# A change to a kernel

A Trainium2 kernel in Tile. Each change is traced through the code before it is run; then its result is given, and at the end why.

## The inputs

From the reference program:

~~~python
D_MODEL = 2048
BATCH = 1
SEQ = 256
DEPTH = 1
HEAD_DIM = 128
N_ATTN_HEADS = 8
ATTN_W = N_ATTN_HEADS * HEAD_DIM
DILATED_PATTERNS = ((128, 1), (512, 4), (2048, 16))
BAND_BLOCK = 128
N_GLA_HEADS = 4
GLA_DK = 128
GLA_DV = 256
GLA_KW = N_GLA_HEADS * GLA_DK
GLA_VW = N_GLA_HEADS * GLA_DV
GLA_GATE_RANK = 16
GLA_TAU = 16.0
GLA_CHUNK = 64
MIX_COLS = 3 * ATTN_W + 2 * GLA_KW + 2 * GLA_VW + GLA_GATE_RANK
N_MEM = 256
N_XATTN_HEADS = 4
XATTN_W = N_XATTN_HEADS * HEAD_DIM
D_FF = 5632
ROPE_THETA = 10000.0
EPS = 1e-6
NEG = -1e30
kernel_name = "hybrid_dilated_gla_macaron_layer"
_drawn_inputs = setup_inputs
def setup_inputs(seed: int = 0) -> dict:
    key = jax.random.key(seed)
    ks = iter(jax.random.split(key, 32))
    L = DEPTH
    def w(shape, fan_in):
        return jax.random.normal(next(ks), shape, jnp.float32) * (fan_in ** -0.5)
    def gain(shape):
        return 1.0 + 0.02 * jax.random.normal(next(ks), shape, jnp.float32)
    return {
        "x": jax.random.normal(next(ks), (BATCH, SEQ, D_MODEL), jnp.float32),
        "mem": jax.random.normal(next(ks), (BATCH, N_MEM, D_MODEL), jnp.float32),
        "ffn1_norm": gain((L, D_MODEL)),
        "ffn1_w_gate": w((L, D_MODEL, D_FF), D_MODEL),
        "ffn1_w_up": w((L, D_MODEL, D_FF), D_MODEL),
        "ffn1_w_down": w((L, D_FF, D_MODEL), D_FF),
        "mix_norm": gain((L, D_MODEL)),
        "w_in": w((L, D_MODEL, MIX_COLS), D_MODEL),
        "attn_q_norm": gain((L, HEAD_DIM)),
        "attn_k_norm": gain((L, HEAD_DIM)),
        "gla_w_gate2": w((L, GLA_GATE_RANK, GLA_KW), GLA_GATE_RANK),
        "gla_b_gate2": 0.01 * jax.random.normal(next(ks), (L, GLA_KW), jnp.float32),
        "gla_out_norm": gain((L, GLA_DV)),
        "w_out": w((L, ATTN_W + GLA_VW, D_MODEL), ATTN_W + GLA_VW),
        "xattn_norm": gain((L, D_MODEL)),
        "mem_norm": gain((L, D_MODEL)),
        "xattn_w_q": w((L, D_MODEL, XATTN_W), D_MODEL),
        "xattn_w_k": w((L, D_MODEL, XATTN_W), D_MODEL),
        "xattn_w_v": w((L, D_MODEL, XATTN_W), D_MODEL),
        "xattn_q_norm": gain((L, HEAD_DIM)),
        "xattn_k_norm": gain((L, HEAD_DIM)),
        "xattn_w_o": w((L, XATTN_W, D_MODEL), XATTN_W),
        "ffn2_norm": gain((L, D_MODEL)),
        "ffn2_w_gate": w((L, D_MODEL, D_FF), D_MODEL),
        "ffn2_w_up": w((L, D_MODEL, D_FF), D_MODEL),
        "ffn2_w_down": w((L, D_FF, D_MODEL), D_FF),
    }
def setup_inputs(seed=0):
    import zlib
    import numpy as np
    out = dict(_drawn_inputs(seed))
    spreads = {}
    factors = {'ffn1_norm': 5.372,
     'mix_norm': 3.38,
     'attn_q_norm': 8.0,
     'attn_k_norm': 8.0,
     'gla_b_gate2': 8.0,
     'gla_out_norm': 7.755,
     'xattn_norm': 8.0,
     'mem_norm': 8.0,
     'xattn_q_norm': 8.0,
     'xattn_k_norm': 8.0,
     'ffn2_norm': 7.815}
    for name, (base, spread) in spreads.items():
        noise = np.random.default_rng([zlib.crc32(name.encode()), seed]).standard_normal(out[name].shape)
        drawn = base * np.exp(spread * noise) if base else spread * noise
        out[name] = __import__('jax').numpy.asarray(drawn.astype(out[name].dtype))
    for name, factor in factors.items():
        out[name] = (out[name] * factor).astype(out[name].dtype)
    return out
~~~

## The kernel

This version passes the check below. Parts that the changes do not touch are left out, as marked.

~~~python
from contextlib import ExitStack
import concourse.bass as bass
import concourse.tile as tile
from concourse import mybir
from concourse.masks import make_identity
from concourse._compat import with_exitstack
F32 = mybir.dt.float32
F32R = mybir.dt.float32r
U32 = mybir.dt.uint32
AF = mybir.ActivationFunctionType
ALU = mybir.AluOpType
AX = mybir.AxisListType
PSUM = bass.MemoryType.PSUM
P = 128
S = 256
TT = S // P
D = 2048
NC = D // 512
FF = 5632
NF = FF // 512
EPS = 1e-6
NEG = 1e30
HD = 128
CH = 64
WPRI = 200
WARM = 10
PR0 = 10
PR1 = 9
ATT = 4
XK = 7
MEML = 3
SCD = 1
SCI = 1
ROPE = 8
XPRI = 170
MEM0 = 2
MEMS = 3
UB = 36
SB = 6
FRAW = 3
FWB = 3
PARTS = ((0, 1, 2, 3), (4, 5, 6, 7), (8, 9, 10))
@with_exitstack
def layer_kernel(ctx: ExitStack, tc: tile.TileContext, A: dict, out: bass.AP):
    nc = tc.nc
    V, SC, G, PE, SY = nc.vector, nc.scalar, nc.gpsimd, nc.tensor, nc.sync
    con = ctx.enter_context(tc.tile_pool(name="con", bufs=1))
    wp = ctx.enter_context(tc.tile_pool(name="wp", bufs=3))
    ws = ctx.enter_context(tc.tile_pool(name="ws", bufs=FWB))
    sp = ctx.enter_context(tc.tile_pool(name="sp", bufs=SB))
    st = ctx.enter_context(tc.tile_pool(name="st", bufs=16))
    pa = ctx.enter_context(tc.tile_pool(name="pa", bufs=4, space=PSUM))
    pm = ctx.enter_context(tc.tile_pool(name="pm", bufs=4, space=PSUM))
    phase = {}
    def open_phase(name, half_step):
        phase.update(half_step=half_step, loads=0,
                     pool=tc.alloc_tile_pool(name=name, bufs=1, reuse_waits="tile"))
    def close_phase():
        phase["pool"].release()
    def U(shape, dt, name):
        return phase["pool"].tile(shape, dt, tag="u", name=name, bufs=UB)
    def FT(tag, bufs, shape, dt, name):
        return phase["pool"].tile(shape, dt, tag=tag, name=name, bufs=bufs)
    def W2(shape, name, dt=F32):
        return sp.tile(shape, dt, tag="w", name=name)
    def ST(n, name):
        return st.tile([P, n], F32, tag="st", name=name)
    def PM(shape, name):
        return pm.tile(shape, F32, tag="ps", name=name)
    pend = []
    def later(n, fn):
        pend.append([n, fn])
    def tick():
        due = []
        for e in pend:
            e[0] -= 1
            if e[0] <= 0:
                due.append(e)
        for e in due:
            pend.remove(e)
            e[1]()
    gain = con.tile([P, 82], F32, name="gain")
    xload, wload = [], []
    open_phase("half1", True)
    with tc.high_priority(100000):
        SY.dma_start(gain, A["gains"])
        for g in range(3):
            raw = wp.tile([P, 4, 512], F32, tag="raw", name="raw")
            wload.append(raw)
            step = 2 if g else 1
            xr = FT("h", 8, [P, 4, S], F32, "xr")
            xload.append(xr)
            for k in range(0, 4, step):
                SY.dma_start(xr[:, k:k + step], A["xT"][g, :, k:k + step])
                SY.dma_start(raw[:, k:k + step], A["ffn1_w_gate"][0, g, :, k:k + step])
    xs = [con.tile([P, TT, 512], F32, name=f"x{c}") for c in range(NC)]
    def load(W, c, g):
        if wload:
            return wload.pop(0)
        kn, n = W.shape[-2:]
        with tc.high_priority(WPRI):
            phase["loads"] += 1
            if phase["half_step"] and phase["loads"] % 2:
                raw = FT("raw", FRAW, [P, kn, n], F32, "raw")
            else:
                raw = wp.tile([P, kn, n], F32, tag="raw", name="raw")
            SY.dma_start(raw, W[c, g])
        return raw
    def split(wh, wl, src):
        SC.copy(wh, src)
        V.tensor_sub(wl, src, wh.bitcast(F32))
    def split_tiles(kn, n):
        return tuple(ws.tile([P, kn, n], F32R, tag=x, name=x) for x in ("wh", "wl"))
    def wgroup(W, c, g, fine=None):
        raw = load(W, c, g)
        n = W.shape[-1]
        kn = W.shape[-2]
        with tc.high_priority(WPRI):
            wh, wl = split_tiles(kn, n)
            for i in range(kn if fine else 1):
                d = slice(i, i + 1) if fine else slice(0, kn)
                if fine:
                    fine(i)
                split(wh[:, d], wl[:, d], raw[:, d])
        ks = [(kn * g + kk, wh[:, kk], wl[:, kk]) for kk in range(kn)]
        yield ks[:kn // 2]
        yield ks[kn // 2:]
    def mm3(acc, lhs, half, first, last, ts=range(TT), seeded=False):
        for t in ts:
            for i, (k, wh, wl) in enumerate(half):
                lh, ll = lhs(k, t)
                PE.matmul(acc[t], lh, wh, start=first and i == 0, stop=False, skip_group_check=seeded)
                PE.matmul(acc[t], lh, wl, start=False, stop=False, skip_group_check=seeded)
                PE.matmul(acc[t], ll, wh, start=False, stop=last and i == len(half) - 1, skip_group_check=seeded)
    def sums_of(ga, gb, put):
        (ah, al), (bh, bl) = ga, gb
        fa, fb = (FT("h", 8, [P, 4, S], F32, n) for n in ("fa", "fb"))
        V.tensor_add(fa, ah.bitcast(F32), al.bitcast(F32))
        V.tensor_add(fb, bh.bitcast(F32), bl.bitcast(F32))
        t0, t1 = slice(0, P), slice(P, S)
        sa, sb = (FT("h", 8, [P, 2, 4, P], F32, n) for n in ("sa", "sb"))
        V.tensor_sub(sa[:, 0], fa[:, :, t1], fb[:, :, t1])
        V.tensor_sub(sa[:, 1], sa[:, 0], fa[:, :, t0])
        V.tensor_sub(sb[:, 0], fa[:, :, t0], fa[:, :, t1])
        V.tensor_add(sb[:, 1], fb[:, :, t0], sa[:, 1])
        for i, x in enumerate((sa, sb)):
            split(*put(i), x)
    def product(acc, lhs, w, start):
        wh, wl = w
        first = start
        for i, j, w in ((0, 0, wh), (1, 0, wh), (0, 1, wl)):
            for k in range(4):
                PE.matmul(acc, lhs(k)[i], w[:, k], start=first, stop=j == 1 and k == 3, skip_group_check=not start)
                first = False
        tick()
    def strassen(Wl, cl, Wr, cr, lhs, ab, sums, groups):
        a, b = ab
        ral, rar = load(Wl, cl, a), load(Wr, cr, a)
        rbr, rbl = load(Wr, cr, b), load(Wl, cl, b)
        def parts(src):
            with tc.high_priority(WPRI):
                wh, wl = split_tiles(4, 512)
                split(wh, wl, src)
            return wh, wl
        def add(dst, x, y):
            with tc.high_priority(WPRI):
                V.tensor_add(dst, x, y)
        def accumulate(dst, x):
            with tc.high_priority(WPRI):
                G.dma_start(dst, x, accum_op=ALU.add)
        def of(g, t):
            return lambda k: lhs(4 * g + k, t)
        def s_(i):
            return lambda k: tuple(x[:, i, k] for x in sums)
        x, y = PM([P, 512], "x"), PM([P, 512], "y")
        c0l, c0r, c1r = (pa.tile([P, 512], F32, tag="acc", name="acc") for _ in range(3))
        product(x, of(a, 0), parts(ral), True)
        with tc.high_priority(WPRI):
            SC.copy(c0l, x)
        add(ral, ral, rar)
        accumulate(rar, rbr)
        product(y, s_(0), parts(ral), True)
        with tc.high_priority(WPRI):
            ys = W2([P, 512], "ys")
            SC.copy(ys, y)
        add(ral, ral, rbr)
        product(x, s_(1), parts(ral), False)
        with tc.high_priority(WPRI):
            V.tensor_sub(c0r, ys, x)
        product(c0l, of(b, 0), parts(rbl), False)
        accumulate(ral, rbl)
        product(x, s_(2), parts(rar), False)
        with tc.high_priority(WPRI):
            V.tensor_sub(c1r, ys, x)
        product(c0r, s_(3), parts(rbr), False)
        accs = ((c0l, x), (c0r, c1r))
        for i, g in enumerate(groups):
            for acc, W, c in zip(accs, (Wl, Wr), (cl, cr)):
                for h, half in enumerate(wgroup(W, c, g)):
                    mm3(acc, lhs, half, False, i == len(groups) - 1 and h == 1, seeded=True)
                    tick()
                if i == 0 and W is Wl and c == cl:
                    product(x, of(b, 1), parts(ral), False)
        return accs
    def proj(W, c, lhs, groups, fine=None, last=False):
        n = W.shape[-1]
        acc = [pa.tile([P, n], F32, tag="acc", name="acc") for _ in range(TT)]
        groups = list(groups)
        for i, g in enumerate(groups):
            if fine and i:
                fine(4 * i)
            if last and i == len(groups) - 1:
                both = [w for half in wgroup(W, c, g) for w in half]
                for t in range(TT):
                    mm3(acc, lhs, both, i == 0, True, (t,))
                break
            for h, half in enumerate(wgroup(W, c, g, fine if i == 0 else None)):
                mm3(acc, lhs, half, i == 0 and h == 0, i == len(groups) - 1 and h == 1)
                tick()
        return acc
    def split_from_psum(hi, lo, ps):
        SC.copy(hi, ps)
        V.tensor_sub(lo, ps, hi.bitcast(F32))
    xT = {}
    def xtiles(c):
        hi = con.tile([P, 4, S], F32R, name=f"xTh{c}", tag=f"xTh{c}")
        lo = con.tile([P, 4, S], F32R, name=f"xTl{c}", tag=f"xTl{c}")
        xT[c] = (hi, lo)
        return hi, lo
    def packed_load(src, k0, n):
        xr = U([P, n, S], F32, "xr")
        SY.dma_start(xr, src[k0 // 4, :, k0 % 4:k0 % 4 + n])
        return xr
    def packed(xr, k0, n, hi, lo, g0):
        if n == 1:
            SC.activation(xr[:, 0], xr[:, 0], AF.Copy, scale=gain[:, g0 + k0:g0 + k0 + 1])
        else:
            G.tensor_tensor(xr, xr, gain[:, g0 + k0:g0 + k0 + n].unsqueeze(2).broadcast_to([P, n, S]), op=ALU.mult)
        SC.copy(hi, xr)
        V.tensor_sub(lo, xr, hi.bitcast(F32))
    def sumsq(c, src, ss):
        for t in range(TT):
            junk = W2([P, 512], "junk")
            SC.activation(junk, src[:, t], AF.Square, accum_out=ss[:, t, c:c + 1])
    def norm_chunk(c, src, g0, ss):
        sumsq(c, src, ss)
        def turn():
            hi, lo = xtiles(c)
            for t in range(TT):
                tp = PM([P, 4, P], "tp")
                for j in range(4):
                    PE.transpose(tp[:, j], src[:, t, j * P:(j + 1) * P], ident)
                xg = W2([P, 4, P], "xg")
                V.tensor_tensor(xg, tp, gain[:, g0 + 4 * c:g0 + 4 * c + 4].unsqueeze(2).broadcast_to([P, 4, P]),
                                op=ALU.mult)
                sl = slice(t * P, (t + 1) * P)
                SC.copy(hi[:, :, sl], xg)
                V.tensor_sub(lo[:, :, sl], xg, hi[:, :, sl].bitcast(F32))
        later(1, turn)
    def lhs_x(k, t):
        hi, lo = xT[k // 4]
        sl = slice(t * P, (t + 1) * P)
        return hi[:, k % 4, sl], lo[:, k % 4, sl]
    def rpow(dst, src):
        G.tensor_tensor(dst, src, mhalf[:, :src.shape[1]], op=ALU.pow)
    def rstd_of(ss, name):
        tot = ST(TT, name + "t")
        V.tensor_reduce(tot, ss, axis=AX.X, op=ALU.add)
        ms = ST(TT, name + "m")
        V.tensor_scalar(ms, tot, 1.0 / D, EPS, op0=ALU.mult, op1=ALU.add)
        r = con.tile([P, TT], F32, name=name)
        rpow(r, ms)
        return r
    def new_ss(name):
        return con.tile([P, TT, NC], F32, name=name)
    def ffn(pre, r, after, fine=None, last=False):
        wg, wu, wd = (A[f"{pre}_w_{n}"] for n in ("gate", "up", "down"))
        hT = {}
        def turn(f, hs):
            hi, lo = (FT("h", 8, [P, 4, S], F32R, n) for n in ("hTh", "hTl"))
            for t in range(TT):
                tp = PM([P, 4, P], "tp")
                for j in range(4):
                    PE.transpose(tp[:, j], hs[t][:, j * P:(j + 1) * P], ident)
                sl = slice(t * P, (t + 1) * P)
                split_from_psum(hi[:, :, sl], lo[:, :, sl], tp)
            hT[f] = (hi, lo)
        def lhs_h(k, t):
            sl = slice(t * P, (t + 1) * P)
            return tuple(p[:, k % 4, sl] for p in hT[k // 4])
        sums = None
        for part in PARTS:
            for f in part:
                if sums is None:
                    gate = proj(wg, f, lhs_x, range(4), fine)
                    if callable(r):
                        r = r()
                else:
                    gate, upv = strassen(wg, f, wu, f, lhs_x, (0, 1), sums, (2, 3))
                sg = []
                with tc.high_priority(WPRI):
                    for t in range(TT):
                        s = W2([P, 512], "sg")
                        SC.activation(s, gate[t], AF.Silu, scale=r[:, t:t + 1])
                        sg.append(s)
                if sums is None:
                    sums = tuple(FT(n, 1, [P, 4, 4, P], F32R, n) for n in ("sh", "sl"))
                    sums_of(xT[0], xT[1], lambda i: tuple(p[:, 2 * i:2 * i + 2] for p in sums))
                    upv = proj(wu, f, lhs_x, range(4))
                hs = []
                with tc.high_priority(WPRI):
                    for t in range(TT):
                        h = W2([P, 512], "h")
                        V.scalar_tensor_tensor(h, upv[t], r[:, t:t + 1], sg[t], op0=ALU.mult, op1=ALU.mult)
                        hs.append(h)
                later(2, lambda f=f, hs=hs: turn(f, hs))
            end = part is PARTS[-1]
            for c in range(NC):
                acc = proj(wd, c, lhs_h, part, last=last and end and c == NC - 1)
                for t in range(TT):
                    V.scalar_tensor_tensor(xs[c][:, t], acc[t], 0.5, xs[c][:, t], op0=ALU.mult, op1=ALU.add)
                if end:
                    after(c)
    def head_scale(acc, r, r2, t, scale_in, sign, name):
        sq = W2([P, 4, HD], "sq")
        SC.activation(sq, acc.rearrange("p (h d) -> p h d", d=HD), AF.Square)
        ss = ST(4, name + "s")
        V.tensor_reduce(ss, sq, axis=AX.X, op=ALU.add)
        ms = ST(4, name + "m")
        a, b = (1.0, HD * EPS) if scale_in else (1.0 / HD, EPS)
        V.tensor_scalar(ms, ss, r2[:, t:t + 1], None, op0=ALU.mult)
        V.tensor_scalar(ms, ms, a, b, op0=ALU.mult, op1=ALU.add)
        rs = ST(4, name + "r")
        rpow(rs, ms)
        f = ST(4, name + "f")
        V.tensor_scalar(f, rs, r[:, t:t + 1], sign, op0=ALU.mult, op1=ALU.mult)
        return f
    def squared(r, name):
        r2 = con.tile([P, TT], F32, name=name)
        V.tensor_mul(r2, r, r)
        return r2
    mhalf = con.tile([P, P], F32, name="mhalf")
# ... lines 343 to 347 left out
        PE.matmul(wps, mhalf, mhalf, start=True, stop=True)
    ident = con.tile([P, P], F32, name="ident")
    make_identity(nc, ident)
    def first(k):
        if k < 4:
            if k == 0:
# ... lines 354 to 358 left out
        else:
            with tc.high_priority(WPRI):
                hi, lo = xtiles(k // 4)
                if xload:
                    xr = xload.pop(0)
                else:
                    xr = FT("h", 8, [P, 4, S], F32, "xr")
                    SY.dma_start(xr, A["xT"][k // 4])
                for j in (0, 2):
                    packed(xr[:, j:j + 2], k + j, 2, hi[:, j:j + 2], lo[:, j:j + 2], 0)
    def load_x():
        ss1 = new_ss("ss1")
        for c in range(NC):
            with tc.high_priority(XPRI - 34 * c):
                SY.dma_start(xs[c], A["x"][0, :, c * 512:(c + 1) * 512].rearrange("(t p) d -> p t d", p=P))
            sumsq(c, xs[c], ss1)
        return rstd_of(ss1, "r1")
    ss2 = new_ss("ss2")
    ffn("ffn1", load_x, lambda c: norm_chunk(c, xs[c], 16, ss2), fine=first)
    r2 = rstd_of(ss2, "r2")
    close_phase()
    open_phase("middle", False)
    win = A["w_in"]
    r2sq = squared(r2, "r2sq")
    rq = con.tile([P, TT], F32, name="rq")
    V.tensor_scalar(rq, r2, float(HD) ** -0.5, None, op0=ALU.mult)
    graw = U([P, 16, 16], F32, "graw")
    SY.dma_start(graw, A["w_rank"])
    ghl = U([P, 16, 32], F32R, "ghl")
    SC.copy(ghl[:, :, 0:16], graw)
    V.tensor_sub(ghl[:, :, 16:32], graw, ghl[:, :, 0:16].bitcast(F32))
    wg2 = U([33, 512], F32, "wg2")
    SY.dma_start(wg2, A["w_rank2"])
    glrT = U([33, S], F32, "glrT")
    G.memset(glrT[32:33, :], 1.0)
    keep = U([P, P], F32, "keep")
    G.memset(keep, 1.0)
    G.memset(keep.rearrange("p (c j) -> p c j", j=CH)[:, :, 0:1], 0.0)
    hm = con.tile([P, 2], F32, name="hm")
    G.memset(hm, 0.0)
    G.memset(hm[0:CH, 0:1], 1.0)
    G.memset(hm[CH:P, 1:2], 1.0)
    cm = U([P, P], U32, "cm")
    SY.dma_start(cm, A["c_chunk"])
    gon = U([P, 256], F32, "gon")
    SY.dma_start(gon, A["gla_out_norm"][0].partition_broadcast(P))
    cnt = U([P, 384], F32, "cnt")
    SY.dma_start(cnt, A["c_count"])
    off = U([P, 384], F32, "off")
    SY.dma_start(off, A["c_mask"])
    def per_t(name):
        return [U([P, 4, P], F32, name) for _ in range(TT)]
    eb, enb, edec = per_t("eb"), per_t("enb"), per_t("edec")
    qeT, keT, kdT = per_t("qeT"), per_t("keT"), per_t("kdT")
    def gated(which, c):
        acc = proj(win, c, lhs_x, range(4))
        sc_ = []
        for t in range(TT):
            qs = U([P, 512], F32, "qs")
            SC.activation(qs, acc[t], AF.Copy, scale=(rq if which == "q" else r2)[:, t:t + 1])
            sc_.append(qs)
        def turn():
            for t in range(TT):
                tp = PM([P, 4, P], "tp")
                for j in range(4):
                    PE.transpose(tp[:, j], sc_[t][:, j * P:(j + 1) * P], ident)
                if which == "q":
                    V.tensor_mul(qeT[t], tp, eb[t])
                else:
                    V.tensor_mul(keT[t], tp, enb[t])
                    V.tensor_mul(kdT[t], tp, edec[t])
        return turn
    q_turn = gated("q", 6)
    r2b = con.tile([P, TT, 32], F32, name="r2b")
    V.tensor_copy(r2b, r2.unsqueeze(2).broadcast_to([P, TT, 32]))
    gps = PM([32, S], "gps")
    for k in range(16):
        hi, lo = xT[k // 4]
        PE.matmul(gps, ghl[:, k], hi[:, k % 4], start=(k == 0), stop=False)
        PE.matmul(gps, ghl[:, k], lo[:, k % 4], start=False, stop=(k == 15))
    rps = PM([32, S], "rps")
    for t in range(TT):
        PE.matmul(rps[:, t * P:(t + 1) * P], r2b[:, t], ident, start=True, stop=True)
    rrow = W2([32, S], "rrow")
    SC.copy(rrow, rps)
    V.tensor_mul(glrT[0:32, :], gps, rrow)
    def decays():
        zps, lzs = [], []
        for t in range(TT):
            zp = PM([P, 4, P], "zp")
            for h in range(4):
                PE.matmul(zp[:, h], wg2[:, h * P:(h + 1) * P], glrT[:, t * P:(t + 1) * P], start=True, stop=True)
            zps.append(zp)
        for t in range(TT):
            lz = U([P, 4, P], F32, "lz")
            SC.activation(lz, zps[t], AF.Abs)
            lzs.append(lz)
        for t in range(TT):
            SC.activation(lzs[t], lzs[t], AF.Exp, scale=-1.0)
        for t in range(TT):
            SC.activation(lzs[t], lzs[t], AF.Ln, bias=1.0)
        for t in range(TT):
            la = U([P, 4, P], F32, "la")
            V.scalar_tensor_tensor(la, zps[t], 0.0, lzs[t], op0=ALU.min, op1=ALU.subtract)
            cb = U([P, 4, P], F32, "cb")
            for h in range(4):
                V.tensor_tensor_scan(cb[:, h], keep, la[:, h], 0.0, op0=ALU.mult, op1=ALU.add)
            cb4 = cb.rearrange("p h (c j) -> p (h c) j", j=CH)
            bd = U([P, 8, CH], F32, "bd")
            V.tensor_tensor(bd, cb4[:, :, CH - 1:CH].broadcast_to([P, 8, CH]), cb4, op=ALU.subtract)
            SC.activation(eb[t], cb, AF.Exp, scale=1.0 / 16.0)
            SC.activation(enb[t], cb, AF.Exp, scale=-1.0 / 16.0)
            SC.activation(edec[t].rearrange("p h (c j) -> p (h c) j", j=CH), bd, AF.Exp, scale=1.0 / 16.0)
    later(1, decays)
    later(7, q_turn)
    k_turn = gated("k", 7)
    kd = []
    def kd_turn():
        for t in range(TT):
            tp = PM([P, 4, P], "tp")
            for j in range(4):
                PE.transpose(tp[:, j], kdT[t][:, j], ident)
            for c in range(2 if t == 0 else 1):
                k_ = U([P, 4, P], F32, "kd")
                SC.activation(k_, tp, AF.Copy, scale=hm[:, c:c + 1])
                kd.append(k_)
    at = per_t("at")
    for t in range(TT):
        G.memset(at[t], 0.0)
    def gated_scores():
        for t in range(TT):
            ap = PM([P, 4, P], "ap")
            for h in range(4):
                PE.matmul(ap[:, h], keT[t][:, h], qeT[t][:, h], start=True, stop=True)
            V.copy_predicated(at[t], cm.unsqueeze(1).broadcast_to([P, 4, P]), ap)
    later(1, k_turn)
    later(3, gated_scores)
    later(4, kd_turn)
    vg = [[U([P, 512], F32, "vg") for _ in range(TT)] for _ in range(2)]
    og = [[U([P, 512], F32, "og") for _ in range(TT)] for _ in range(2)]
    sts = {}
    orr = {}
    def states(p2):
        for c in range(3):
            t, j = c // 2, c % 2
            dsp = PM([P, 2, 256], "dsp")
            for hh in range(2):
                PE.matmul(dsp[:, hh], kd[c][:, 2 * p2 + hh], vg[p2][t][:, hh * 256:hh * 256 + 256], start=True, stop=True)
            sh = U([P, 2, 256], F32, "sh")
            if c == 0:
                SC.copy(sh, dsp)
            else:
                for hh in range(2):
                    V.scalar_tensor_tensor(sh[:, hh], sts[p2, c - 1][:, hh],
                                           eb[t][:, 2 * p2 + hh, j * CH + CH - 1:j * CH + CH], dsp[:, hh],
                                           op0=ALU.mult, op1=ALU.add)
            sts[p2, c] = sh
    def outputs(p2):
        oss = ST(4, "oss")
        for t in range(TT):
            op = PM([P, 2, 256], "op")
            for hh in range(2):
                h = 2 * p2 + hh
                PE.matmul(op[:, hh], at[t][:, h], vg[p2][t][:, hh * 256:hh * 256 + 256], start=True, stop=True)
                for c in (2 * t, 2 * t + 1):
                    if c:
                        rows = slice((c % 2) * CH, (c % 2) * CH + CH)
                        PE.matmul(op[rows, hh], qeT[t][:, h, rows], sts[p2, c - 1][:, hh], start=False,
                                  stop=False, skip_group_check=True)
            SC.copy(og[p2][t], op.rearrange("p a b -> p (a b)"))
            for hh in range(2):
                junk = W2([P, 256], "junk")
                SC.activation(junk, og[p2][t][:, hh * 256:hh * 256 + 256], AF.Square,
                              accum_out=oss[:, 2 * t + hh:2 * t + hh + 1])
        om = ST(4, "om")
        V.tensor_scalar(om, oss, 1.0 / 256, EPS, op0=ALU.mult, op1=ALU.add)
        rr = con.tile([P, 4], F32, name=f"orr{p2}")
        rpow(rr, om)
        orr[p2] = rr
    for p2 in range(2):
        acc = proj(win, 8 + p2, lhs_x, range(4))
        for t in range(TT):
            SC.activation(vg[p2][t], acc[t], AF.Copy, scale=r2[:, t:t + 1])
        later(1, lambda p2=p2: states(p2))
        later(3, lambda p2=p2: outputs(p2))
    mT = {}
    def gate_turn(p2, o2s):
        for t in range(TT):
            hi = U([P, 4, P], F32R, "mTh")
            lo = U([P, 4, P], F32R, "mTl")
            tp = PM([P, 4, P], "tp")
            for j in range(4):
                PE.transpose(tp[:, j], o2s[t][:, j * P:(j + 1) * P], ident)
            split_from_psum(hi, lo, tp)
            mT[2 + p2, t] = (hi, lo)
    for p2 in range(2):
        acc = proj(win, 10 + p2, lhs_x, range(4))
        o2s = []
        for t in range(TT):
            sr = W2([P, 2, 256], "sr")
            SC.activation(sr, acc[t].rearrange("p (a b) -> p a b", b=256), AF.Silu, scale=r2[:, t:t + 1])
            gs_ = W2([P, 2, 256], "gsr")
            G.tensor_tensor(gs_, sr, gon.unsqueeze(1).broadcast_to([P, 2, 256]), op=ALU.mult)
            o2 = U([P, 512], F32, "o2")
            for hh in range(2):
                vs = slice(hh * 256, hh * 256 + 256)
                V.scalar_tensor_tensor(o2[:, vs], og[p2][t][:, vs], orr[p2][:, 2 * t + hh:2 * t + hh + 1], gs_[:, hh],
                                       op0=ALU.mult, op1=ALU.mult)
            o2s.append(o2)
        later(2, lambda p2=p2, o2s=o2s: gate_turn(p2, o2s))
    gb = W2([P, 4, HD], "gb")
    SY.dma_start(gb.rearrange("p a d -> p (a d)"), A["rope_gains"].partition_broadcast(P))
    tab = per_t("tab")
    for t in range(TT):
        SY.dma_start(tab[t], A["c_rope"][t * P:(t + 1) * P])
        G.tensor_tensor(tab[t], tab[t], gb, op=ALU.mult)
    T = {}
    pn = {}
    def roped(which, g, i, c):
        acc = proj(win, c, lhs_x, range(4))
        qns = []
        for t in range(TT):
            f = head_scale(acc[t], r2, r2sq, t, which == "q", 1.0, which)
            un = W2([P, 4, 2, 64], "un")
            for h in range(4):
                SC.activation(un[:, h].rearrange("p s d -> p (s d)"), acc[t][:, h * HD:(h + 1) * HD], AF.Copy,
                              scale=f[:, h:h + 1])
            a_ = tab[t][:, 2 * i].unsqueeze(1).broadcast_to([P, 4, HD])
            t1 = W2([P, 4, HD], "t1")
            G.tensor_tensor(t1, un.rearrange("p h s d -> p h (s d)"), a_, op=ALU.mult)
            t2 = W2([P, 4, 2, 64], "t2")
            for s in range(2):
                b_ = tab[t][:, 2 * i + 1, 64 * s:64 * s + 64].unsqueeze(1).broadcast_to([P, 4, 64])
                V.tensor_tensor(t2[:, :, s], un[:, :, 1 - s], b_, op=ALU.mult)
            qn = U([P, 4, HD], F32, "qn")
            V.tensor_add(qn, t1, t2.rearrange("p h s d -> p h (s d)"))
            qns.append(qn)
        def turn():
            for h0 in (0, 2):
                tp = PM([P, 2, TT, P], "tp")
                for j in range(2):
                    for t in range(TT):
                        PE.transpose(tp[:, j, t], qns[t][:, h0 + j], ident)
                dst = U([P, 2, S], F32, which + "T")
                SC.copy(dst, tp.rearrange("p a t d -> p a (t d)"))
                T[which, g, h0] = dst
        later(ROPE, turn)
    def scores(g, h0):
        qT, kT = T["q", g, h0], T["k", g, h0]
        for j in range(2):
            h = h0 + j
            sc = PM([P, 384], "sc")
            PE.matmul(sc[:, 0:128], qT[:, j, 0:128], kT[:, j, 0:128], start=True, stop=True)
            PE.matmul(sc[:, 128:384], qT[:, j, 128:256], kT[:, j, :], start=True, stop=True)
            s_ = W2([P, 384], "s_")
            mn = ST(2, "mn")
            den = ST(2, "den")
            p_ = W2([P, 384], "p_")
            pc = U([P, 384], F32, "pc")
            for t, sl in ((0, slice(0, 128)), (1, slice(128, 384))):
                V.tensor_tensor_reduce(s_[:, sl], sc[:, sl], off[:, sl], 1.0, 3e38, ALU.add, ALU.min, mn[:, t:t + 1])
                SC.activation(p_[:, sl], s_[:, sl], AF.Exp, bias=mn[:, t:t + 1], scale=-1.0)
                V.scalar_tensor_tensor(pc[:, sl], p_[:, sl], 1.0, cnt[:, sl], op0=ALU.mult, op1=ALU.mult,
                                       accum_out=den[:, t:t + 1])
            rd = ST(2, "rd")
            V.reciprocal(rd, den)
            for t, sl in ((0, slice(0, 128)), (1, slice(128, 384))):
                SC.activation(pc[:, sl], pc[:, sl], AF.Copy, scale=rd[:, t:t + 1])
            pn[g, h] = pc
    def probs_turn(g):
        for h in range(4):
            tp = PM([P, 3, P], "tp")
            for j in range(3):
                PE.transpose(tp[:, j], pn[g, h][:, j * P:(j + 1) * P], ident)
            pT = U([P, 3, P], F32, "pT")
            SC.copy(pT, tp)
            pn[g, h] = pT
    def attend(g, va):
        for h0 in (0, 2):
            hi = U([P, 2, S], F32R, "mTh")
            lo = U([P, 2, S], F32R, "mTl")
            op = PM([P, 2, S], "op")
            for j in range(2):
                h = h0 + j
                hs = slice(h * HD, (h + 1) * HD)
                PE.matmul(op[:, j], va[0][:, hs], pn[g, h][:, 0:2].rearrange("p a b -> p (a b)"), start=True, stop=False)
                PE.matmul(op[:, j, 128:256], va[1][:, hs], pn[g, h][:, 2], start=False, stop=True)
            split_from_psum(hi, lo, op)
            mT[g, "h", h0] = (hi, lo)
    def values(g):
        acc = proj(win, 4 + g, lhs_x, range(4))
        va = []
        for t in range(TT):
            v_ = U([P, 512], F32, "va")
            SC.activation(v_, acc[t], AF.Copy, scale=r2[:, t:t + 1])
            va.append(v_)
        later(ATT, lambda: attend(g, va))
    def lhs_m(k, t):
        g = k // 4
        if g >= 2:
            return tuple(p[:, k % 4] for p in mT[g, t])
        return tuple(p[:, k % 2, t * P:(t + 1) * P] for p in mT[g, "h", k % 4 // 2 * 2])
    roped("q", 0, 0, 0)
    roped("k", 0, 1, 2)
    later(ROPE + SCD, lambda: scores(0, 0))
    later(ROPE + SCD + SCI, lambda: scores(0, 2))
    roped("q", 1, 0, 1)
    later(PR0, lambda: probs_turn(0))
    roped("k", 1, 1, 3)
    later(ROPE + SCD, lambda: scores(1, 0))
    later(ROPE + SCD + SCI, lambda: scores(1, 2))
    ssm = new_ss("ssm")
    mm = {}
    def mem_chunk(c):
        xrs = [packed_load(A["memT"], 4 * c + j, 2) for j in (0, 2)]
        def split():
            for j in (0, 2):
                hi = U([P, 2, S], F32R, "memh")
                lo = U([P, 2, S], F32R, "meml")
                packed(xrs[j // 2], 4 * c + j, 2, hi, lo, 48)
                mm[2 * c + j // 2] = (hi, lo)
        later(MEML, split)
    def mem_sq(c):
        for t in range(TT):
            mr = U([P, 512], F32, "mr")
            SY.dma_start(mr, A["mem"][0, t * P:(t + 1) * P, c * 512:(c + 1) * 512])
            junk = W2([P, 512], "junk")
            SC.activation(junk, mr, AF.Square, accum_out=ssm[:, t, c:c + 1])
    def lhs_mem(k, t):
        return tuple(p[:, k % 2, t * P:(t + 1) * P] for p in mm[k // 2])
    for c in range(NC):
        later(MEM0 + MEMS * c, lambda c=c: mem_chunk(c))
    values(0)
    later(PR1, lambda: probs_turn(1))
    values(1)
    for c in range(NC):
        later(1 + c, lambda c=c: mem_sq(c))
    def heads_T(acc, r, rsq, which, gcol, n):
        uns = []
        for t in range(TT):
# ... lines 699 to 702 left out
            uns.append(un)
        def turn():
            for h0 in (0, 2):
                tp = PM([P, 2, TT, P], "tp")
                for j in range(2):
                    for t in range(TT):
                        PE.transpose(tp[:, j, t], uns[t][:, h0 + j], ident)
                dst = U([P, 2, S], F32, which + "T")
                SC.activation(dst, tp.rearrange("p a t d -> p a (t d)"), AF.Copy, scale=gain[:, gcol:gcol + 1])
                T["x" + which, h0] = dst
        later(n, turn)
    acc = proj(A["xattn_w_k"], 0, lhs_mem, range(4))
# ... lines 715 to 719 left out
        acc = proj(A["w_out"], c, lhs_m, (2, 3, 0, 1))
# ... lines 721 to 725 left out
    acc = proj(A["xattn_w_q"], 0, lhs_x, range(4))
# ... lines 727 to 744 left out
    def xprobs_turn(h0):
        for h in (h0, h0 + 1):
            tp = PM([P, 2, TT, P], "tp")
            for t in range(TT):
                for j in range(2):
                    PE.transpose(tp[:, j, t], xp[h][:, t, j * P:(j + 1) * P], ident)
            pT = U([P, 2, S], F32, "pT")
            SC.copy(pT, tp.rearrange("p a b c -> p a (b c)"))
            xp[h] = pT
# ... lines 754 to 758 left out
    def xattend(h0, vm):
        hi = U([P, 2, S], F32R, "oh")
        lo = U([P, 2, S], F32R, "ol")
        op = PM([P, 2, S], "op")
        for a in range(2):
            for j in range(2):
                PE.matmul(op[:, a], vm[:, j, a * HD:(a + 1) * HD], xp[h0 + a][:, j], start=(j == 0), stop=(j == 1))
        split_from_psum(hi, lo, op)
        ox[h0 // 2] = (hi, lo)
    def lhs_o(k, t):
        return tuple(p[:, k % 2, t * P:(t + 1) * P] for p in ox[k // 2])
    for hv in range(2):
        acc = proj(A["xattn_w_v"], hv, lhs_mem, range(2))
# ... lines 772 to 777 left out
    for c in range(0, NC, 2):
        pair = (c, c + 1)
        acc = {d: [pa.tile([P, 512], F32, tag="acc", name="acc") for _ in range(TT)] for d in pair}
        gens = {d: wgroup(wo, d, 0) for d in pair}
        for h in range(2):
            for d in pair:
                mm3(acc[d], lhs_o, next(gens[d]), h == 0, h == 1)
                tick()
        for d in pair:
            for t in range(TT):
                V.tensor_add(xs[d][:, t], acc[d][t], xs[d][:, t])
            norm_chunk(d, xs[d], 64, ss4)
    r4 = rstd_of(ss4, "r4")
    close_phase()
    def store(c):
        for t in range(TT):
            SC.dma_start(out[0, t * P:(t + 1) * P, c * 512:(c + 1) * 512], xs[c][:, t])
    open_phase("half2", True)
    ffn("ffn2", r4, store, last=True)
    close_phase()
    assert not pend
def _pack(w, n=512):
    import numpy as np
    w = np.asarray(w)
    kn = 2048 // n
    K, N = w.shape
    return np.ascontiguousarray(w.reshape(K // (P * kn), kn, P, N // n, n).transpose(3, 0, 2, 1, 4))
def _columns(x):
    import numpy as np
    return np.ascontiguousarray(np.asarray(x).T.reshape(NC, 4, P, S).transpose(0, 2, 1, 3))
def _layouts(a):
    import numpy as np
# ... lines 810 to 837 left out
    cnt = np.zeros((S, S), np.float32)
    for w, r in ((128, 1), (512, 4), (2048, 16)):
        cnt += (j <= i) & ((i - j) % r == 0) & ((i - j) // r <= w // r)
    cnt = np.concatenate([cnt[:P, :P], cnt[P:]], axis=1)
# ... lines 842 to 845 left out
def kernel(**inputs):
# ... lines 847 to 853 left out
    for name, a in list(_layouts(inputs).items()) + list(_constants().items()):
        a = _np.ascontiguousarray(a)
        arrays[f"in_{name}_dram"] = a
        args[name] = nc.dram_tensor(f"in_{name}_dram", a.shape, _mybir.dt.from_np(a.dtype), kind="ExternalInput").ap()
    out = nc.dram_tensor("out_0_dram", (1, S, D), F32, kind="ExternalOutput").ap()
# ... lines 859 to 863 left out
~~~

## The check

Each version is built for the chip and then run in the instruction-level simulator with its race detector on. The run must end, and the outputs must be finite and agree with the reference within bounds. A version can fail by a data race, a semaphore race, a deadlock, NaN or inf, wrong values, a read of memory that it has not written, or a refusal by the build. The simulator fills memory that was never written with NaN and refuses most reads of bytes that still belong to an earlier tile. Tile gives a tile its slot at its first write; tiles of one tag take their slots in the order in which the code first writes them, while other ready work may be reordered; a deadlock over slots is found when the kernel is built. The race detector takes semaphore waits and drains, with what follows from them, as order. Queue order serves between TensorE's matmuls and transposes, except in the row-tile case below; on another engine it does not order a compute instruction's write after an earlier compute instruction's read, whatever the distance. It also counts as data races, when nothing orders them, two engines on one PSUM bank and 32-partition quadrant, reads included; two matmuls from different row tiles of one tiling mode into one bank and quadrant; and two Pool instructions in which different Q7 cores both read or both write the same 16 partitions, the cores being counted from each operand's start partition. A wait on an engine's compute instruction covers its earlier compute instructions. Most reads of SBUF or PSUM bytes last written under another tensor's name are refused, padding included.

## Change 1, to the kernel above

~~~diff
--- before.py
+++ after.py
@@ -35,7 +35,8 @@
 XPRI = 170
 MEM0 = 2
 MEMS = 3
-UB = 36
+UB = 24
+MB = 12
 SB = 6
 FRAW = 3
 FWB = 3
@@ -52,15 +53,21 @@
     pa = ctx.enter_context(tc.tile_pool(name="pa", bufs=4, space=PSUM))
     pm = ctx.enter_context(tc.tile_pool(name="pm", bufs=4, space=PSUM))
     phase = {}
-    def open_phase(name, half_step):
-        phase.update(half_step=half_step, loads=0,
-                     pool=tc.alloc_tile_pool(name=name, bufs=1, reuse_waits="tile"))
+    dr = ctx.enter_context(tc.tile_pool(name="dr", bufs=1, space=bass.MemoryType.DRAM))
+    def open_phase(name, raws):
+        phase.update(raws=raws, loads=0, pool=tc.alloc_tile_pool(name=name, bufs=1, reuse_waits="tile"))
     def close_phase():
         phase["pool"].release()
+    def open_stage(name, raws):
+        phase.update(raws=raws, loads=0, stage=tc.alloc_tile_pool(name=name, bufs=1, reuse_waits="tile"))
+    def close_stage():
+        phase.pop("stage").release()
     def U(shape, dt, name):
         return phase["pool"].tile(shape, dt, tag="u", name=name, bufs=UB)
     def FT(tag, bufs, shape, dt, name):
-        return phase["pool"].tile(shape, dt, tag=tag, name=name, bufs=bufs)
+        return phase.get("stage", phase["pool"]).tile(shape, dt, tag=tag, name=name, bufs=bufs)
+    def MT(shape, dt, name):
+        return phase["stage"].tile(shape, dt, tag="m", name=name, bufs=MB)
     def W2(shape, name, dt=F32):
         return sp.tile(shape, dt, tag="w", name=name)
     def ST(n, name):
@@ -81,7 +88,7 @@
             e[1]()
     gain = con.tile([P, 82], F32, name="gain")
     xload, wload = [], []
-    open_phase("half1", True)
+    open_phase("half1", FRAW)
     with tc.high_priority(100000):
         SY.dma_start(gain, A["gains"])
         for g in range(3):
@@ -93,15 +100,15 @@
             for k in range(0, 4, step):
                 SY.dma_start(xr[:, k:k + step], A["xT"][g, :, k:k + step])
                 SY.dma_start(raw[:, k:k + step], A["ffn1_w_gate"][0, g, :, k:k + step])
-    xs = [con.tile([P, TT, 512], F32, name=f"x{c}") for c in range(NC)]
+    xs = [con.tile([P, TT, 512], F32, tag=f"x{c}", name=f"x{c}") for c in range(NC)]
     def load(W, c, g):
         if wload:
             return wload.pop(0)
         kn, n = W.shape[-2:]
         with tc.high_priority(WPRI):
             phase["loads"] += 1
-            if phase["half_step"] and phase["loads"] % 2:
-                raw = FT("raw", FRAW, [P, kn, n], F32, "raw")
+            if phase["raws"] and phase["loads"] % 2 == 0:
+                raw = FT("raw", phase["raws"], [P, kn, n], F32, "raw")
             else:
                 raw = wp.tile([P, kn, n], F32, tag="raw", name="raw")
             SY.dma_start(raw, W[c, g])
@@ -132,19 +139,29 @@
                 PE.matmul(acc[t], lh, wh, start=first and i == 0, stop=False, skip_group_check=seeded)
                 PE.matmul(acc[t], lh, wl, start=False, stop=False, skip_group_check=seeded)
                 PE.matmul(acc[t], ll, wh, start=False, stop=last and i == len(half) - 1, skip_group_check=seeded)
-    def sums_of(ga, gb, put):
+    def sums_of(ga, gb, scratch, put):
         (ah, al), (bh, bl) = ga, gb
-        fa, fb = (FT("h", 8, [P, 4, S], F32, n) for n in ("fa", "fb"))
+        fa, fb, sa, sb = scratch()
         V.tensor_add(fa, ah.bitcast(F32), al.bitcast(F32))
         V.tensor_add(fb, bh.bitcast(F32), bl.bitcast(F32))
         t0, t1 = slice(0, P), slice(P, S)
-        sa, sb = (FT("h", 8, [P, 2, 4, P], F32, n) for n in ("sa", "sb"))
         V.tensor_sub(sa[:, 0], fa[:, :, t1], fb[:, :, t1])
         V.tensor_sub(sa[:, 1], sa[:, 0], fa[:, :, t0])
         V.tensor_sub(sb[:, 0], fa[:, :, t0], fa[:, :, t1])
         V.tensor_add(sb[:, 1], fb[:, :, t0], sa[:, 1])
+        sums = []
         for i, x in enumerate((sa, sb)):
-            split(*put(i), x)
+            h, l = (put(2 * i + j, [P, 2, 4, P]) for j in range(2))
+            split(h, l, x)
+            sums.append((h, l))
+        return sums
+    def h_scratch():
+        return tuple(FT("h", 8, s, F32, n) for n, s in
+                     (("fa", [P, 4, S]), ("fb", [P, 4, S]), ("sa", [P, 2, 4, P]), ("sb", [P, 2, 4, P])))
+    def raw_scratch():
+        f = wp.tile([P, 2, 4, S], F32, tag="raw", name="f")
+        d = wp.tile([P, 2, 2, 4, P], F32, tag="raw", name="s")
+        return f[:, 0], f[:, 1], d[:, 0], d[:, 1]
     def product(acc, lhs, w, start):
         wh, wl = w
         first = start
@@ -171,7 +188,7 @@
         def of(g, t):
             return lambda k: lhs(4 * g + k, t)
         def s_(i):
-            return lambda k: tuple(x[:, i, k] for x in sums)
+            return lambda k: tuple(x[:, i % 2, k] for x in sums[i // 2])
         x, y = PM([P, 512], "x"), PM([P, 512], "y")
         c0l, c0r, c1r = (pa.tile([P, 512], F32, tag="acc", name="acc") for _ in range(3))
         product(x, of(a, 0), parts(ral), True)
@@ -304,8 +321,7 @@
                         SC.activation(s, gate[t], AF.Silu, scale=r[:, t:t + 1])
                         sg.append(s)
                 if sums is None:
-                    sums = tuple(FT(n, 1, [P, 4, 4, P], F32R, n) for n in ("sh", "sl"))
-                    sums_of(xT[0], xT[1], lambda i: tuple(p[:, 2 * i:2 * i + 2] for p in sums))
+                    sums = sums_of(xT[0], xT[1], h_scratch, lambda i, s: FT("s", 4, s, F32R, "s"))
                     upv = proj(wu, f, lhs_x, range(4))
                 hs = []
                 with tc.high_priority(WPRI):
@@ -374,10 +390,16 @@
             sumsq(c, xs[c], ss1)
         return rstd_of(ss1, "r1")
     ss2 = new_ss("ss2")
-    ffn("ffn1", load_x, lambda c: norm_chunk(c, xs[c], 16, ss2), fine=first)
+    kept = [dr.tile([P, TT, 512], F32, name=f"kept{c}") for c in range(NC)]
+    def normed(c):
+        SY.dma_start(kept[c], xs[c])
+        norm_chunk(c, xs[c], 16, ss2)
+    ffn("ffn1", load_x, normed, fine=first)
     r2 = rstd_of(ss2, "r2")
     close_phase()
-    open_phase("middle", False)
+    open_phase("middle", 0)
+    with tc.high_priority(WPRI):
+        mixs = sums_of(xT[0], xT[1], raw_scratch, lambda i, s: con.tile(s, F32R, tag=f"x{i}", name="s"))
     win = A["w_in"]
     r2sq = squared(r2, "r2sq")
     rq = con.tile([P, TT], F32, name="rq")
@@ -391,27 +413,24 @@
     SY.dma_start(wg2, A["w_rank2"])
     glrT = U([33, S], F32, "glrT")
     G.memset(glrT[32:33, :], 1.0)
-    keep = U([P, P], F32, "keep")
+    small = U([P, 512], F32, "small")
+    keep, gon, cm = small[:, 0:P], small[:, P:3 * P], small[:, 3 * P:].bitcast(U32)
     G.memset(keep, 1.0)
     G.memset(keep.rearrange("p (c j) -> p c j", j=CH)[:, :, 0:1], 0.0)
     hm = con.tile([P, 2], F32, name="hm")
     G.memset(hm, 0.0)
     G.memset(hm[0:CH, 0:1], 1.0)
     G.memset(hm[CH:P, 1:2], 1.0)
-    cm = U([P, P], U32, "cm")
     SY.dma_start(cm, A["c_chunk"])
-    gon = U([P, 256], F32, "gon")
     SY.dma_start(gon, A["gla_out_norm"][0].partition_broadcast(P))
-    cnt = U([P, 384], F32, "cnt")
-    SY.dma_start(cnt, A["c_count"])
-    off = U([P, 384], F32, "off")
-    SY.dma_start(off, A["c_mask"])
     def per_t(name):
         return [U([P, 4, P], F32, name) for _ in range(TT)]
     eb, enb, edec = per_t("eb"), per_t("enb"), per_t("edec")
     qeT, keT, kdT = per_t("qeT"), per_t("keT"), per_t("kdT")
-    def gated(which, c):
-        acc = proj(win, c, lhs_x, range(4))
+    open_stage("pairs", FRAW)
+    def pair(cl, cr):
+        return strassen(win, cl, win, cr, lhs_x, (0, 1), mixs, (2, 3))
+    def gated(which, acc):
         sc_ = []
         for t in range(TT):
             qs = U([P, 512], F32, "qs")
@@ -428,20 +447,20 @@
                     V.tensor_mul(keT[t], tp, enb[t])
                     V.tensor_mul(kdT[t], tp, edec[t])
         return turn
-    q_turn = gated("q", 6)
     r2b = con.tile([P, TT, 32], F32, name="r2b")
     V.tensor_copy(r2b, r2.unsqueeze(2).broadcast_to([P, TT, 32]))
-    gps = PM([32, S], "gps")
-    for k in range(16):
-        hi, lo = xT[k // 4]
-        PE.matmul(gps, ghl[:, k], hi[:, k % 4], start=(k == 0), stop=False)
-        PE.matmul(gps, ghl[:, k], lo[:, k % 4], start=False, stop=(k == 15))
-    rps = PM([32, S], "rps")
-    for t in range(TT):
-        PE.matmul(rps[:, t * P:(t + 1) * P], r2b[:, t], ident, start=True, stop=True)
-    rrow = W2([32, S], "rrow")
-    SC.copy(rrow, rps)
-    V.tensor_mul(glrT[0:32, :], gps, rrow)
+    def rank():
+        gps = PM([32, S], "gps")
+        for k in range(16):
+            hi, lo = xT[k // 4]
+            PE.matmul(gps, ghl[:, k], hi[:, k % 4], start=(k == 0), stop=False)
+            PE.matmul(gps, ghl[:, k], lo[:, k % 4], start=False, stop=(k == 15))
+        rps = PM([32, S], "rps")
+        for t in range(TT):
+            PE.matmul(rps[:, t * P:(t + 1) * P], r2b[:, t], ident, start=True, stop=True)
+        rrow = W2([32, S], "rrow")
+        SC.copy(rrow, rps)
+        V.tensor_mul(glrT[0:32, :], gps, rrow)
     def decays():
         zps, lzs = [], []
         for t in range(TT):
@@ -469,9 +488,10 @@
             SC.activation(eb[t], cb, AF.Exp, scale=1.0 / 16.0)
             SC.activation(enb[t], cb, AF.Exp, scale=-1.0 / 16.0)
             SC.activation(edec[t].rearrange("p h (c j) -> p (h c) j", j=CH), bd, AF.Exp, scale=1.0 / 16.0)
-    later(1, decays)
-    later(7, q_turn)
-    k_turn = gated("k", 7)
+    later(3, rank)
+    later(6, decays)
+    acc_q, acc_k = pair(6, 7)
+    q_turn, k_turn = gated("q", acc_q), gated("k", acc_k)
     kd = []
     def kd_turn():
         for t in range(TT):
@@ -491,9 +511,10 @@
             for h in range(4):
                 PE.matmul(ap[:, h], keT[t][:, h], qeT[t][:, h], start=True, stop=True)
             V.copy_predicated(at[t], cm.unsqueeze(1).broadcast_to([P, 4, P]), ap)
-    later(1, k_turn)
-    later(3, gated_scores)
-    later(4, kd_turn)
+    later(1, q_turn)
+    later(2, k_turn)
+    later(4, gated_scores)
+    later(5, kd_turn)
     vg = [[U([P, 512], F32, "vg") for _ in range(TT)] for _ in range(2)]
     og = [[U([P, 512], F32, "og") for _ in range(TT)] for _ in range(2)]
     sts = {}
@@ -535,12 +556,11 @@
         rr = con.tile([P, 4], F32, name=f"orr{p2}")
         rpow(rr, om)
         orr[p2] = rr
-    for p2 in range(2):
-        acc = proj(win, 8 + p2, lhs_x, range(4))
+    for p2, acc in enumerate(pair(8, 9)):
         for t in range(TT):
             SC.activation(vg[p2][t], acc[t], AF.Copy, scale=r2[:, t:t + 1])
-        later(1, lambda p2=p2: states(p2))
-        later(3, lambda p2=p2: outputs(p2))
+        later(1 + p2, lambda p2=p2: states(p2))
+        later(4 + p2, lambda p2=p2: outputs(p2))
     mT = {}
     def gate_turn(p2, o2s):
         for t in range(TT):
@@ -551,8 +571,7 @@
                 PE.transpose(tp[:, j], o2s[t][:, j * P:(j + 1) * P], ident)
             split_from_psum(hi, lo, tp)
             mT[2 + p2, t] = (hi, lo)
-    for p2 in range(2):
-        acc = proj(win, 10 + p2, lhs_x, range(4))
+    for p2, acc in enumerate(pair(10, 11)):
         o2s = []
         for t in range(TT):
             sr = W2([P, 2, 256], "sr")
@@ -565,7 +584,11 @@
                 V.scalar_tensor_tensor(o2[:, vs], og[p2][t][:, vs], orr[p2][:, 2 * t + hh:2 * t + hh + 1], gs_[:, hh],
                                        op0=ALU.mult, op1=ALU.mult)
             o2s.append(o2)
-        later(2, lambda p2=p2, o2s=o2s: gate_turn(p2, o2s))
+        later(2 + p2, lambda p2=p2, o2s=o2s: gate_turn(p2, o2s))
+    cnt = U([P, 384], F32, "cnt")
+    SY.dma_start(cnt, A["c_count"])
+    off = U([P, 384], F32, "off")
+    SY.dma_start(off, A["c_mask"])
     gb = W2([P, 4, HD], "gb")
     SY.dma_start(gb.rearrange("p a d -> p (a d)"), A["rope_gains"].partition_broadcast(P))
     tab = per_t("tab")
@@ -574,8 +597,7 @@
         G.tensor_tensor(tab[t], tab[t], gb, op=ALU.mult)
     T = {}
     pn = {}
-    def roped(which, g, i, c):
-        acc = proj(win, c, lhs_x, range(4))
+    def roped(which, g, i, acc):
         qns = []
         for t in range(TT):
             f = head_scale(acc[t], r2, r2sq, t, which == "q", 1.0, which)
@@ -602,7 +624,7 @@
                 dst = U([P, 2, S], F32, which + "T")
                 SC.copy(dst, tp.rearrange("p a t d -> p a (t d)"))
                 T[which, g, h0] = dst
-        later(ROPE, turn)
+        later(ROPE + i, turn)
     def scores(g, h0):
         qT, kT = T["q", g, h0], T["k", g, h0]
         for j in range(2):
@@ -658,23 +680,25 @@
         if g >= 2:
             return tuple(p[:, k % 4] for p in mT[g, t])
         return tuple(p[:, k % 2, t * P:(t + 1) * P] for p in mT[g, "h", k % 4 // 2 * 2])
-    roped("q", 0, 0, 0)
-    roped("k", 0, 1, 2)
-    later(ROPE + SCD, lambda: scores(0, 0))
-    later(ROPE + SCD + SCI, lambda: scores(0, 2))
-    roped("q", 1, 0, 1)
-    later(PR0, lambda: probs_turn(0))
-    roped("k", 1, 1, 3)
-    later(ROPE + SCD, lambda: scores(1, 0))
-    later(ROPE + SCD + SCI, lambda: scores(1, 2))
+    for g in range(2):
+        for i, acc in enumerate(pair(g, 2 + g)):
+            roped("qk"[i], g, i, acc)
+        later(ROPE + 1 + SCD, lambda g=g: scores(g, 0))
+        later(ROPE + 1 + SCD + SCI, lambda g=g: scores(g, 2))
+    later(3, lambda: probs_turn(0))
+    close_stage()
+    open_stage("memory", 0)
+    with tc.high_priority(WPRI):
+        for c in range(NC):
+            xs[c] = con.tile([P, TT, 512], F32, tag=f"x{c}", name=f"x{c}")
+            SY.dma_start(xs[c], kept[c])
     ssm = new_ss("ssm")
     mm = {}
     def mem_chunk(c):
         xrs = [packed_load(A["memT"], 4 * c + j, 2) for j in (0, 2)]
         def split():
             for j in (0, 2):
-                hi = U([P, 2, S], F32R, "memh")
-                lo = U([P, 2, S], F32R, "meml")
+                hi, lo = ((MT if c < 3 else U)([P, 2, S], F32R, n) for n in ("memh", "meml"))
                 packed(xrs[j // 2], 4 * c + j, 2, hi, lo, 48)
                 mm[2 * c + j // 2] = (hi, lo)
         later(MEML, split)
@@ -788,11 +812,12 @@
                 V.tensor_add(xs[d][:, t], acc[d][t], xs[d][:, t])
             norm_chunk(d, xs[d], 64, ss4)
     r4 = rstd_of(ss4, "r4")
+    close_stage()
     close_phase()
     def store(c):
         for t in range(TT):
             SC.dma_start(out[0, t * P:(t + 1) * P, c * 512:(c + 1) * 512], xs[c][:, t])
-    open_phase("half2", True)
+    open_phase("half2", FRAW)
     ffn("ffn2", r4, store, last=True)
     close_phase()
     assert not pend
~~~

### Trace

1. The diff in order.
 - `UB` 36→24, new `MB = 12`; DRAM pool `dr`; stage pools nested in the phase pool; `FT` uses the stage if one is open; `MT` tag "m".
 - `xs` gets explicit tags `x0..x3`; `load` sends even loads, not odd, to the phase raw tag.
 - `sums_of` takes scratch and `put`, returning two (h, l) pairs; `s_` indexes them.
 - `normed` copies `xs[c]` to `kept[c]`; `mixs` occupies tags x0..x3.
 - `small` packs keep, gon and cm; cnt and off move later; rank is delayed; ten w_in projections become five `pair` calls; delays are renumbered.
 - `xs` is reloaded from `kept`; the mem tiles for c<3 go to "m"; a stage is closed at the end.

2. Space. Formerly the middle phase took 36×2 KiB = 72 KiB. Now it takes 24×2 = 48 KiB plus a stage of 3×8 = 24 KiB (pairs) or 12×2 = 24 KiB (memory): 72 KiB again. The half phases held 8×4 + 24 + 2×8 = 72 KiB; four "s" tiles of 2·4·128·4 = 4 KiB are again 16 KiB. `mixs` tiles are 4 KiB, as is `xs[c]` (2·512·4). `f` and `d` are 8 KiB, equal to a raw tile. Nothing grows. Stages open and close inside the phase, last in first out.

3. Are the sums the same? `sums[i // 2]` and `i % 2`: i=0,1 read sa's halves, i=2,3 sb's, matching the old 0:2 and 2:4 slices. `x[:, i % 2, k]` is [P,128]. `raw_scratch` gives fa, fb as [P,4,S] and sa, sb as [P,2,4,P], all fully written before `split` reads them.

4. Tag x3: does the write of `mixs` deadlock? `after(3)` leaves `later(1, turn)` pending when ffn returns, so old `xs[3]` is still read by transposes traced at the first tick of `pair(6, 7)`, after the traced write of the new x3 tile. That write is the last instruction of `sums_of`, and it must wait for the later-traced release. Does the release need x3? Turn(3) runs at the end of `product(x, of(a, 0), ...)`, which reads xT[0] and `ral`. `ral` is load 1, a "wp" slot: f, d and ral are exactly three. Turn(3) needs two "ps" slots beside x, and y is first written later. x2 and x3 are read only by products 5 and 6. So transposes can go, xs[3] is released, x3 is written, d is freed. No cycle; other ready work may go ahead. x0, x1 and x2 have all readers traced already.

5. `rbr` is load 3, in wp: it takes f's slot, freed once sa and sb are formed, which depends on nothing late. Each strassen makes 8 loads, so parity holds; each raw pool keeps at most two of the four long-lived tiles and has a third slot for the wgroups. In half1 the parity moves `ral` to the phase tag, with the same two-per-pool count.

6. PSUM. x lives from product 1 to its evacuation, y until `ys`. Closures at tick 2 have two "ps" slots left, and from tick 3 three. rank (tick 3) uses two, decays (tick 6) two, states, outputs and scores one at a time. "acc" takes three of four. Seeded `c0l`, `c0r`, `c1r` need set has_written bits, because the Trainium skill says ScalarE and VectorE writes do not change them. The four acc banks were last written over all 512 columns by full projections of the first FFN and then by earlier pairs, so the bits are set and accumulation adds to the seeds.

7. Timing of closures. Products give ticks 1–6, then wgroups and the late product 9 more: 15 per pair. Pair(6,7): turn(3) at 1, rank at 3 (xT[3] exists), decays at 6, then q and k evacuation. Pair(8,9): q_turn 1, k_turn 2, gated_scores 4, kd_turn 5. Pair(10,11): states 1, 2; outputs 4, 5, before o2 reads og and orr. Pair(0,2): gate_turn 2, 3. Pair(1,3): q and k turns 8 and 9, scores 10 and 11. Each consumer follows its producer.

8. U slots, live counts in traced order against 24. After decays and both evacuations: small, 6 decay tiles, 4 qs, then at 2: 13. k_turn peaks at 17. After vg: small, eb2, at2, qeT2, kd3, vg4 = 14. states(1) peaks at 20. After o2: 4; cnt, off, tab: 8. gate_turn peaks at 14, leaving 12. qn of g=0: 16; its scores peak at 18. qn of g=1 comes and tab dies: 18.

9. From `values(0)`: tick 2 mem loads, 20; tick 3 probs 21; ticks 5 and 8 peak at 22, leaving 20; va makes 22 (cnt, off, mT8, pT4, k qn2, qT2, xrs2, va2). Tick 9 kT: 24, exactly full, then 22. Ticks 10 and 11 peak at 24 again; cnt and off then die: 20. mem_chunk(3) 22; attend(0) 22, leaving 18; split 3 leaves 20; va of `values(1)` 22; probs 23; attend(1) peaks at 24, leaving mT16 + mem4 = 20.

10. After that heads_T (partly left out) adds at most what it added before. Old peak there: mT16 + mem16 + up to 4 = 36; new: 16 + 4 + 4 = 24, since 12 mem tiles sit in "m". c<3 times 4 tiles fills MB exactly. After w_out the mT tiles die, so the loss of 12 slots no longer matters.

11. `ys` sits in tag "w" (6 slots) until c1r; ticks 3–5 inside it add rrow, or xg or junk, one or two at a time. scores run at ticks 10 and 11, outside it.

12. `kept`: written after the final add on each xs[c], read by a DMA that Tile orders after that write. The Trainium skill says DMAs need a completion wait between them; Tile emits one. The reload waits for the last products reading `mixs`, all traced earlier. Hidden w_out lines read `xs[c]` from the updated list; `norm_chunk` received its own src. `small`: three disjoint column ranges each written before reading, under one name; the bitcast is DMA-written and read as uint32.

13. Values: the FFN's algebra is applied to 4+4 of 16 k-tiles, with groups 2 and 3 by mm3. Extra rounding from subtractions meets attention gains of 8×8; an error near 1e-6 relative stays small in the logits.

14. Weighing: the riskiest access is the write of x3 while turn(3) still awaits tracing. It closes because that turn depends only on `product(x, of(a, 0), parts(ral), True)` and free slots. The U tag touches 24 without exceeding it. A slot deadlock is the main residual risk, then accuracy. The forecast is a pass.

Verdict before the run: it passes the check (chance of passing: 77 in 100).

### Result

The version passed the check. It also gave the right result on a Trainium2 chip.

## Why change 1 passed

A near version deadlocked:

~~~text
DeadlockException: Deadlock detected!
Tile memh_7096 (needed by I-7099, InstTensorCopy from kernel.py::256) is waiting for a slot of tag 'm' of pool 'memory' (bufs=12); all of that tag's slots are held by memh_6802, memh_6807, memh_6872, memh_6877, memh_7026, memh_7031, meml_6803, meml_6808, meml_6873, meml_6878, meml_7027, meml_7032.
Tile wh_8055 (needed by I-8057, InstTensorCopy from kernel.py::117) is waiting for a slot of tag 'wh' (without tag= or offset=, a tile's tag is its name) of pool 'ws' (bufs=3); all of that tag's slots are held by wh_7308, wh_7975, wh_8025.
[cut]
~~~

From that version to this one:

~~~diff
--- before.py
+++ after.py
@@ -699,5 +699,5 @@
         def split():
             for j in (0, 2):
-                hi, lo = (MT([P, 2, S], F32R, n) for n in ("memh", "meml"))
+                hi, lo = ((MT if c < 3 else U)([P, 2, S], F32R, n) for n in ("memh", "meml"))
                 packed(xrs[j // 2], 4 * c + j, 2, hi, lo, 48)
                 mm[2 * c + j // 2] = (hi, lo)
~~~

The tightest place is storage for the memory operand. `mem_chunk` makes four tiles per chunk, `hi` and `lo` for two values of `j`, so four chunks make 16. `MB = 12` gives tag "m" twelve slots.

All 16 are live together: `proj(A["xattn_w_k"], 0, lhs_mem, range(4))` reads every chunk, and the later `proj(A["xattn_w_v"], hv, lhs_mem, range(2))` reads the tiles again. No tile of chunks 0 to 2 is released before the fourth chunk is needed.

`hi, lo = ((MT if c < 3 else U)([P, 2, S], F32R, n) for n in ("memh", "meml"))` puts 3 × 4 = 12 tiles in "m" and the last four in "u". By then the printed code has freed room in "u": 18 tiles are live when the last split starts.

The near version sent all 16 to `MT`. Its message shows `memh_7096` waiting for tag 'm' with twelve holders, six memh and six meml. Their release needs the later V projections, which stand behind a K projection that needs the waiting chunk. The second wait, for `wh_8055`, is likely a consequence, since weights cannot drain past the stalled projection; the message is cut.

The rule comes from the code and the message: a tag's simultaneously live tiles may not exceed its `bufs`.

The trace in hindsight. The forecast was right. Step 10 decided it: "c<3 times 4 tiles fills MB exactly".

Counting slots as last reads free them, steps 8 and 9 overstate peaks. "k_turn peaks at 17" is 13, "states(1) peaks at 20" is 17, "gate_turn peaks at 14" is 12, "its scores peak at 18" is 17. "Tick 9 kT: 24, exactly full" is 23, and "attend(1) peaks at 24" is 22. In the same way "tick 3 probs 21" is 20, "Ticks 10 and 11 peak at 24 again" is 23, "attend(0) 22" is 20 and "probs 23" is 22. Step 9 also leaves out the `mr` tiles of `mem_sq`, which use `U` in ticks 17 to 20; 22 plus two is still 24.

Step 11 wrongly names `xg` among the tiles made while `ys` is live: the only `norm_chunk` turn inside a pair runs at tick 1, before `ys` is written.

Steps 10 and 12 rest partly on left-out `heads_T` and w_out lines. The passing build settles the slot doubts of steps 4, 9 and 10; the run, on the chip too, settles accuracy in step 13.

To carry over. When tiles move from one pool tag to a smaller one, count how many are live before the first reader that needs them all, and compare with `bufs`. Count the overflow against the free slots of the tag that receives it, including short-lived tiles made by delayed closures.
